# A change to a kernel

A Trainium2 kernel in raw Bass. Each change is traced through the code before it is run; then its result is given, and at the end why.

## The inputs

From the reference program:

~~~python
D_MODEL = 1024
BATCH = 1
SEQ = 512
DEPTH = 2
CHUNK = 64
Q_BLOCK = 128
D_MIX = D_MODEL
N_GROUPS = 4
GROUP_WIDTH = D_MIX // N_GROUPS
HEAD_DIM = 64
GROUP_HEADS = GROUP_WIDTH // HEAD_DIM
MLA_Q_LORA = D_MODEL // 4
MLA_KV_LORA = D_MODEL // 8
MLA_NOPE = HEAD_DIM
MLA_ROPE = HEAD_DIM // 2
MLA_V = HEAD_DIM
ROPE_BASE = 10000.0
DIFF_QK = HEAD_DIM // 2
IDX_HEADS = 8
IDX_DIM = 32
TOPK_MAX = 256
CONV_WIDTH = 3
NUM_BUCKETS = 32
MAX_DISTANCE = 128
N_BIAS_HEADS = 2 * GROUP_HEADS + GROUP_HEADS
NORM_EPS = 1e-6
NEG = -1e30
IN_COLS = sum(w for _, w in IN_SPLITS)
DEPTH_2 = 1
MIX_WIDTH = D_MODEL
N_HEADS = MIX_WIDTH // HEAD_DIM
N_HEADS_B = N_HEADS // 4
N_HEADS_A = N_HEADS - N_HEADS_B
WIDTH_A = N_HEADS_A * HEAD_DIM
WIDTH_B = N_HEADS_B * HEAD_DIM
DILATED_PATTERNS = ((128, 1), (512, 4), (2048, 16))
DIL_BLOCK = 128
MOBA_BLOCK = 256
MOBA_TOPK = 3
MOBA_QCHUNK = 64
N_MEM = 256
CROSS_HEADS = 4
CROSS_HEAD_DIM = D_MODEL // CROSS_HEADS
REL_BUCKETS = 32
def setup_inputs(seed=0):
    out = dict(first_inputs(seed))
    for name, value in second_inputs(seed + 1).items():
        if name != "x":
            out[name + "_2"] = value
    return out
def setup_inputs(seed=0):
    import zlib
    import numpy as np
    out = dict(_drawn_inputs(seed))
    spreads = {}
    factors = {'mla_qa_g': 8.0,
     'mla_kva_g': 7.48,
     'g_out_b_2': 3.321,
     'g_cross_2': 8.0,
     'g_mem_2': 8.0,
     'g_ffn2_2': 3.751}
    for name, (base, spread) in spreads.items():
        noise = np.random.default_rng([zlib.crc32(name.encode()), seed]).standard_normal(out[name].shape)
        drawn = base * np.exp(spread * noise) if base else spread * noise
        out[name] = __import__('jax').numpy.asarray(drawn.astype(out[name].dtype))
    for name, factor in factors.items():
        out[name] = (out[name] * factor).astype(out[name].dtype)
    return out
~~~

## The kernel

This version passes the check below. Parts that the changes do not touch are left out, as marked.

~~~python
from contextlib import ExitStack
import numpy as np
import concourse.bass as bass
from concourse import mybir
P = 128
S = 512
D = 1024
KC = D // P
NT = S // P
NQB = S // P
DEPTH = 2
CHUNK = 64
# ... lines 13 to 15 left out
MEM = 256
# ... lines 17 to 20 left out
RING = 4
SLOT = 8 * P
LAYER_SLOTS = 44
# ... lines 24 to 40 left out
STREAM = ("QI0", "QI1", "KI", "KR", "CQ0", "CQ1", "CKV", "BQ0", "BQ1", "BK0", "BK1", "SQ0", "SQ1", "SK0", "SK1",
          "VT0", "VT1", "VT2", "VT3", "GT0", "GT1", "GT2", "GT3", "UQ", "UK", "UV", "GT4", "GT5", "GT6", "GT7",
          "DB0", "DB1", "DC0", "DC1", "DH0", "DH1") + tuple(f"OUT{c}" for c in range(KC))
# ... lines 44 to 50 stand in the diff
    + tuple(f"OUT{c}" for c in range(KC))
JOB = {name: n for n, name in enumerate(JOBS)}
# ... lines 53 to 56 left out
SLOT_OF = {name: i for i, name in enumerate(TAKE)}
SLOT_JOB = [JOB[{"UQ": "UQ3", "UK": "UQ1", "UV": "UQ3", "KI": "KR"}.get(name, name)] for name in TAKE]
# ... lines 59 to 64 left out
MIX_WINDOWS = (
    ("Q1", "K1", "VT1"),
# ... lines 67 to 75 left out
GROUP_B = 2
MIX_GUESTS = {"Q1": {2: "VN0", 4: "MT0"}, "K1": {4: "MT1"}, "VT1": {4: "MT2"}, "Q2": {1: "VN1", 4: "MT3"},
# ... lines 78 to 85 left out
MIX_JOB = {name: FFN1_JOB + FFN_JOBS + n for n, name in enumerate(MIX_JOBS)}
# ... lines 87 to 124 left out
for _n in range(2, LAYER_SLOTS + 2):
    if is_split(_n):
        PREP.setdefault({RAW[-1] + 1: "UK1", RAW[-1] + 2: "UQ2"}.get(_n, JOBS[SLOT_JOB[half_before(_n)]]), []).append(_n)
# ... lines 128 to 133 left out
LATENT_AT = ((2, 5), (2, 7), (3, 1))
IDX_OF = [[4 * m + g for m, (job, k) in enumerate(IDX_AT) if job == i for g in range(4)] for i in range(len(IDX_JOBS))]
# ... lines 136 to 141 stand in the diff
def step_qb(s):
    return QB_ORDER[s // 2 % 4 if s < B_STEPS else s % 4]
# ... lines 144 to 154 left out
def fill_plan():
    pieces = []
    for name in FILLERS:
# ... lines 158 to 174 left out
END = {name: s for s, fills in enumerate(PLAN) for name, k in fills}
ENDED = [[name for name in FILLERS if END[name] == s] for s in range(FILL_STEPS)]
O_STEP = (10, 18, 22, 26, 32, 34)
# ... lines 178 to 192 left out
Y_HIGH = {0: C_STEP, 1: O_STEP[3] + 1, 2: END["SR0"] + 1, 3: END["SR1"] + 1, 4: O_STEP[4] + 1, 5: O_STEP[5],
          6: max(END["GT6"], END["DH0"]) + 3, 7: max(END["GT7"], END["DH1"]) + 3}
Y_ORDER = sorted(range(KC), key=lambda c: (Y_HIGH[c], c))
# ... lines 196 to 248 left out
def build(nc, x, wstream, params, gains, tab1, tab2, hot1, hot2, rope, ident_in, mem, lines1, lines2, out):
    ctx = ExitStack()
    with ctx:
# ... lines 252 to 259 left out
        def sem(name):
            return ctx.enter_context(nc.semaphore(name))
# ... lines 262 to 265 left out
        turned = [bank("turned0"), bank("turned1")]
# ... lines 267 to 269 left out
        whi = sb("whi", [P, 2, SLOT])
# ... lines 271 to 275 left out
        R = sb("R", [P, S])
        ident = sb("ident", [P, P])
        ones = sb("ones", [P, P])
        prob = sb("prob", [P, 4, S])
        sq = prob
        pT = sb("pT", [P, 4, S])
# ... lines 282 to 292 left out
        ms = sb("ms", [P, 16])
# ... lines 294 to 310 left out
        yhi = over("yhi", "arena", [P, KC, S], at[0])
# ... lines 312 to 332 left out
        wT = pT[0:8, 1, :]
        at[0] = 0
        xnat = view(NT, D)
# ... lines 336 to 359 left out
        wload = [sem(f"wload{s}") for s in range(RING)]
        hi_ready = sem("hi_ready")
        lo_ready, pool_lo_ready = sem("lo_ready"), sem("pool_lo_ready")
# ... lines 363 to 369 stand in the diff
        bias1_masked, zero2_set, gain2_ready = sem("bias1_masked"), sem("zero2_set"), sem("gain2_ready")
        job_done = sem("job_done")
# ... lines 372 to 378 left out
        hh_ready, h_ready = sem("hh_ready"), sem("h_ready")
        last_ready, gnext_ready = sem("last_ready"), sem("gnext_ready")
# ... lines 381 to 386 stand in the diff
        bhi_ready, b_ready, chi_ready, c_ready = sem("bhi_ready"), sem("b_ready"), sem("chi_ready"), sem("c_ready")
        krope_moved, krope_step, kA_ready = sem("krope_moved"), sem("krope_step"), sem("kA_ready")
# ... lines 389 to 399 left out
        x_bank = (proj[0], proj[1], turned[0], turned[1], score[0], score[1], opsum[0], opsum[1])
# ... lines 401 to 420 left out
        B_PARTS = {"BQ0": (bqT, bq_hi, bq_lo), "BK0": (bkT, bk_hi, bk_lo), "BQ1": (bqT, bq_hi, bq_lo), "BK1": (bkT, bk_hi, bk_lo)}
        C_PARTS = {"SQ0": (cqT, cq_hi, cq_lo), "SK0": (ckT, ck_hi, ck_lo), "SQ1": (cqT, cq_hi, cq_lo), "SK1": (ckT, ck_hi, ck_lo)}
        B_NAMES, C_NAMES = list(B_PARTS), list(C_PARTS)
        UNITS = layer_units()
        cbias_users = [a for a, u in enumerate(UNITS) if u[0] == "C" and u[2]]
# ... lines 426 to 439 left out
        def wait_out(eng, L, *names):
            for b in range(2):
                last = max((JOB[name] for name in names if bank_of(L, name) == b), default=None)
                if last is not None:
                    eng.wait_ge(job_free[b], uses(L, JOBS[last]) + 1)
# ... lines 445 to 464 left out
        final_bank = [proj[FINAL_JOB % 2], proj[1 - FINAL_JOB % 2], score[0], score[1], opsum[0], opsum[1], turned[1],
                      proj[FINAL_JOB % 2]]
        def x_turned(eng, c):
            if c < 2:
                eng.wait_ge(job_done, XT_JOB + c + 1)
            else:
                eng.wait_ge(xt_done, c - 1)
        block = ctx.enter_context(nc.Block())
        @block.sync
        def _(sp):
            for n, (tab, hot, heads) in enumerate(((tab1, hot1, N_B1), (tab2, hot2, N_B2))):
                sp.dma_start(tabbuf[0:34, n, 0:heads], tab).then_inc(tab_loaded[n], 16)
# ... lines 477 to 490 stand in the diff
            def load(n, s):
                src = wstream[n] if isinstance(n, int) else wstream[bass.ds(n, 1)].rearrange("a p n -> p (a n)")
                sp.dma_start(ring[:, s, :], src).then_inc(wload[s], 16)
            for L in range(DEPTH):
                for i in range(LAYER_SLOTS):
                    sp.wait_ge(job_done, layer_job(L, JOBS[SLOT_JOB[i]]) + 1)
                    to = L * LAYER_SLOTS + i + RING
                    load(to - to % LAYER_SLOTS + TAKE_FROM[to % LAYER_SLOTS] if to < FFN1_AT else to, i % RING)
            def load_v(n):
                u, block = (stream_of(n) - PAIR_AT - 4 * KC) % 2, stream_of(n) // 2 * 2
                assert (PAIR_AT + 4 * KC) % 2 == 0
                src = bass.AP(wstream.tensor, block * P * SLOT + u * 4 * P, [[SLOT, P], [P * SLOT, 2], [1, 4 * P]])
                sp.dma_start(ring[:, n % RING, :].rearrange("p (b n) -> p b n", b=2), src).then_inc(wload[n % RING], 16)
            def load2(first, last):
                for n in range(first, last):
                    if n + RING < N_SLOTS:
                        slot_used(sp, n)
# ... lines 508 to 511 left out
            def load_ffn(n0, j0):
                with sp.Fori(0, FC // 2) as i:
                    for s in range(4):
                        sp.wait_ge(job_done, i * 4 + (j0 + s + 1))
                        load(i * 4 + (stream_of(n0) + s + RING), s)
                load2(n0 + 2 * FC, n0 + FFN_SLOTS)
            def load_bias2(heads):
                for h in heads:
                    sp.dma_start(bias2[:, h, :], bass.AP(lines2.tensor, h * FW, [[1, P], [1, S]])).then_inc(bias2_loaded, 16)
            load_bias2(range(B2_EARLY))
            load_ffn(FFN1_AT, FFN1_JOB)
            sp.wait_ge(job_done, FFN1_JOB + FFN_JOBS)
            load_bias2(range(B2_EARLY, N_B2))
            sp.dma_start(memnat, mem.rearrange("(t p) d -> p t d", p=P)).then_inc(mem_loaded, 16)
            load2(PAIR_AT, FFN2_AT)
            load_ffn(FFN2_AT, FFN2_JOB)
            for n in range(8):
                t, half = n // 2, n % 2
                sp.wait_ge(onat_ready[half], t + 1)
                sp.dma_start(out[t * P:(t + 1) * P, half * S:(half + 1) * S], onat[:, t, half * S:(half + 1) * S])\
                    .then_inc(out_saved, 16)
            sp.wait_ge(out_saved, 16 * 8)
        @block.gpsimd
        def _(pool):
            pool.memset(ones[:, :], 1.0).then_inc(ones_set, 1)
            pool.memset(halves[:, :], 0.0).then_inc(ones_set, 1)
            pool.memset(mhalf[:, :], -0.5).then_inc(ones_set, 1)
            pool.wait_ge(ones_set, 3)
            pool.memset(halves[0:HD, 0:1], 1.0).then_inc(ones_set, 1)
            pool.memset(halves[HD:P, 1:2], 1.0).then_inc(ones_set, 1)
            def root(n):
                pool.tensor_tensor(ms[:, 0:n], ms[:, 0:n], mhalf[:, 0:n], ALU.pow).then_inc(root_ready, 1)
            def make_low(s, h, count):
                pool.wait_ge(hi_ready, count)
# ... lines 546 to 549 left out
            def add_square(ready, count, c):
# ... lines 551 to 553 left out
                pool.tensor_tensor(sq[:, 3, :], sq[:, 0, :] if c == 1 else sq[:, 3, :], sq_last if c == KC - 1 else sq[:, c % 3, :],
                                   ALU.add).then_inc(sq_added, 1)
# ... lines 556 to 558 left out
            pool.wait_ge(ones_set, 5)
# ... lines 560 to 567 left out
            def layer(L):
# ... lines 569 to 591 left out
                for h in range(4):
                    pool.tensor_tensor(kA[rows, h, :], krope[rows, 0, :], krope[rows, 1, :], ALU.add).then_inc(kA_ready, 1)
                pool.wait_ge(kA_ready, L * 4 + 4)
                def q_rope(h, low):
# ... lines 596 to 600 left out
                    pool.tensor_tensor(qA[rows, h, :], qA[rows, h, :], swq[rows, h, :], ALU.add).then_inc(qA_ready, 1)
                    pool.wait_ge(qA_ready, L * 4 + (h + 1))
                def low_b(name):
                    src, hi, lo = B_PARTS[name]
                    n, pair = B_NAMES.index(name), int(name[2])
                    pool.wait_ge(bhi_ready, L * 4 + (n + 1))
                    pool.tensor_tensor(rounded(lo[:, pair, :]), src[:, pair, :], hi[:, pair, :], ALU.subtract).then_inc(b_ready, 1)
                    pool.wait_ge(b_ready, L * 4 + (n + 1))
                def low_c(name):
                    src, hi, lo = C_PARTS[name]
                    n, pair = C_NAMES.index(name), int(name[2])
                    pool.wait_ge(chi_ready, L * 4 + (n + 1))
                    pool.tensor_tensor(rounded(lo[:, pair, :]), src[:, pair, :], hi[:, pair, :], ALU.subtract).then_inc(c_ready, 1)
                def c_bias(a):
# ... lines 615 to 621 left out
                    pool.tensor_tensor(cbias[:, n % 4, 0:width(qb)], index[:, qb - 1, 0:width(qb)],
                                       rising(bias1[:, 8 + 2 * pair + h, :], width(qb)), ALU.add).then_inc(cbias_ready, 1)
# ... lines 624 to 638 left out
            def add_both(L):
                for c in range(1, KC):
# ... lines 641 to 646 left out
                    pool.tensor_tensor(sqg[0], sqg[0], sqg_of(c), ALU.add).then_inc(sqg_added, 1)
# ... lines 648 to 665 left out
            for s in range(MIX_FILLED):
                if s - 2 in O2_STEP and O2_STEP[s - 2] == GROUP_B - 1:
                    pool.wait_ge(o2sq_ready, GROUP_B)
                    pool.tensor_tensor(o2sqB[:, 0, :], o2sqB[:, 0, :], o2sqB[:, 1, :], ALU.add).then_inc(o2B_added, 1)
                if s - 2 in O2_STEP and O2_STEP[s - 2] > GROUP_B:
# ... lines 671 to 674 left out
                    pool.tensor_tensor(o2sq[:, 0, :], o2sq[:, 0, :], o2sq[:, 1, :], ALU.add).then_inc(o2sq_added, 1)
# ... lines 676 to 685 left out
            norm_root(SPREAD_NO[R_FFN2])
            add_squares(N_FINAL)
# ... lines 688 to 693 stand in the diff
                    j = BIAS_JOB + 2 * n + half
                    if j >= 2:
# ... lines 696 to 700 left out
            for tok in range(NT):
                pe.wait_ge(x_loaded[tok], 16)
                for c in range(KC):
                    if tok == 0 and c < 2:
                        pe.wait_ge(job_free[c], XT_JOB // 2)
                    mm = pe.transpose(x_bank[c][:, tok * P:(tok + 1) * P], xnat[:, tok, c * P:(c + 1) * P], ident[:, :])
                    if tok == NT - 1:
                        mm.then_inc(job_done if c < 2 else xt_done, 1)
            pe.wait_ge(ones_set, 5)
            def add_squares(to, col, chunk, first=False, blocks=NT, weights=None):
                w = ones[:, 0:1] if weights is None else weights
                n = w.shape[1]
                for t in range(blocks):
                    mm = pe.matmul(to[:, col + n * t:col + n * (t + 1)], chunk[:, t * P:(t + 1) * P], w,
                                   start=(first and t == 0), stop=False, skip_group_check=True)
                return mm
            def norm_sum(n):
                pe.wait_ge(sq_added, (n - 1) * (KC - 1) + (KC - 1))
                add_squares(turned[0], 0, sq[:, 3, :], True).then_inc(sum_done, 1)
            def spread_roots(to, factors, rows=P, row0=0, blocks=NT):
                for t in range(blocks):
                    mm = pe.matmul(to[row0:row0 + rows, t * P:(t + 1) * P], ones[:, 0:rows], factors[:, t, :],
                                   start=True, stop=True)
                return mm
            def norm_spread(r):
                pe.wait_ge(spread_ready, r + 1)
                spread_roots(turned[1], spread[0]).then_inc(spread_done, 1)
            def products(b, s, h, blocks, hi, lo, rhs, first=True, last=True, there=None):
                for n, k in enumerate(blocks):
# ... lines 730 to 732 left out
                    for p, (w, v) in enumerate(((whi[:, h, cols], hi), (whi[:, h, cols], lo), (wlo[:, s, cols], hi))):
                        mm = pe.matmul(b, rounded(w), rounded(rhs(v, k)), start=(first and n == 0 and p == 0),
                                       stop=(last and n == len(blocks) - 1 and p == 2))
                return mm
            def chunk_of(v, k):
# ... lines 738 to 743 stand in the diff
                        pe.wait_ge(h_ready, k + 1)
                        for v in (hhi, hlo):
# ... lines 746 to 753 left out
            for L in range(DEPTH):
# ... lines 755 to 777 left out
                def raw_slot(name):
                    i = SLOT_OF[name]
                    pe.wait_ge(wload[i % RING], L * (16 * LAYER_SLOTS // RING) + 16 * (i // RING + 1))
                    return ring[:, i % RING, :]
                def turn_v(n):
# ... lines 783 to 786 left out
                        pe.wait_ge(o_free[n - 2], L * 3 + 1)
                    for t in range(NT):
                        mm = pe.transpose(V_BANK[n][:, t * P:(t + 1) * P], vstage[:, n % 2, t * P:(t + 1) * P], ident[:, :])
# ... lines 790 to 796 stand in the diff
                        mm.then_inc(wi_turned, 1)
                def spread_there(k):
                    if k == SPREAD_CHUNK:
                        if L == 0:
                            pe.wait_ge(xt_out, 1)
# ... lines 802 to 807 left out
                if L == 0:
                    pe.wait_ge(xt_out, 2)
                    pe.wait_ge(xt_out2, 4)
                in_job("KR")
                in_job("CQ0", turn_w)
                def idx_quad(n):
# ... lines 814 to 818 left out
                    for p, (q, k) in enumerate(((idx_hi, idx_hi), (idx_hi, idx_lo), (idx_lo, idx_hi))):
# ... lines 820 to 826 left out
                for n, name in enumerate(IDX_JOBS):
                    for k in range(KC):
# ... lines 829 to 831 left out
                        if (n, k) in LATENT_AT:
                            c = LATENT_AT.index((n, k))
                            pe.wait_ge(latsq_ready, L * 3 + (c + 1))
                            mm = add_squares(turned[0], NT * (c // 2), sq[:, c, :], c == 0)
                            if c == 2:
                                mm.then_inc(latsum_done, 1)
                for k in range(KC):
                    in_chunk("VT0", k)
                    if k == 0:
                        pe.wait_ge(spread_ready, L * LAYER_ROOTS + (R_LATENT + 1))
                        spread_roots(turned[1], spread[0][:, 0:NT, :])
                        spread_roots(turned[0], spread[0][:, NT:2 * NT, :]).then_inc(spread_done, 1)
# ... lines 844 to 857 left out
                def up_v(half):
                    w, b = raw_slot("UV"), opsum[1]
                    pe.wait_ge(up_out, L * 4 + 2 + half)
                    for t in range(2):
                        tok = (2 * half + t) * P
# ... lines 863 to 974 left out
                def out_chunks(c, chunks, wait=False):
# ... lines 976 to 980 left out
                    mm = products(proj[bank_of(L, name)][:, :], i % RING, half_of(i), chunks, yhi, ylo, chunk_of,
                                  first=(chunks[0] == Y_ORDER[0]), last=(chunks[-1] == Y_ORDER[-1]),
                                  there=(lambda k: pe.wait_ge(y_ready, L * KC + (Y_ORDER.index(k) + 1))) if wait else None)
# ... lines 984 to 998 left out
            def h_there(norm):
                def there(k):
# ... lines 1001 to 1003 left out
                    if norm == N_FIRST and k == SUM_CHUNK:
                        pe.wait_ge(sq_added, (norm - 1) * (KC - 1) + (KC - 1))
                        add_squares(turned[0], 0, sq[:, 3, :]).then_inc(sum_done, 1)
                        pe.wait_ge(sqg_ready, DEPTH * (KC - 1) + 1)
                        add_squares(turned[0], NT, sqg_of(KC - 1)).then_inc(sumg_done, 1)
# ... lines 1009 to 1012 left out
            def spread_there(r):
                def there(k):
                    if k == (SPREAD_CHUNK if r != R_FIRST else SPREAD_CHUNK + 1):
                        norm_spread(r)
                        if r == R_FIRST:
                            spread_roots(turned[0], spread[0][:, NT:2 * NT, :]).then_inc(R1_ready, 1)
# ... lines 1019 to 1054 left out
            def kv_chunk(name, k):
# ... lines 1056 to 1068 left out
                else:
                    u, t = n % 2, k // 4
                    kk, tok = 4 * u + k % 4, slice(t * P, (t + 1) * P)
# ... lines 1072 to 1185 left out
            for k in range(KC):
# ... lines 1187 to 1193 left out
                if k == 5:
                    pe.wait_ge(o2sq_ready, KC)
                    add_squares(turned[0], 0, sq[:, 0, :]).then_inc(o2sum_done, 1)
# ... lines 1197 to 1200 left out
            spread_roots(turned[0], spread[0][:, NT:2 * NT, :]).then_inc(spread_done, 1)
# ... lines 1202 to 1261 left out
            for n in range(8):
# ... lines 1263 to 1265 left out
                if n == 1:
                    pe.wait_ge(sq_added, (N_FINAL - 1) * (KC - 1) + (KC - 2))
                    add_squares(turned[0], 0, sq[:, 3, :], True)
                    pe.wait_ge(sq_ready, (N_FINAL - 1) * KC + KC)
                    add_squares(turned[0], 0, sq_last).then_inc(sum_done, 1)
# ... lines 1271 to 1278 left out
        def _(act):
            for t in range(NT):
                act.dma_start(xnat[:, t, :], x[t * P:(t + 1) * P, :]).then_inc(x_loaded[t], 16)
                if t == 0:
                    act.dma_start(ident[:, :], ident_in).then_inc(ident_loaded, 16)
            act.dma_start(par[:, :], params[0]).then_inc(par_loaded, 16)
# ... lines 1285 to 1291 stand in the diff
                    j = BIAS_JOB + 2 * n + half
                    act.wait_ge(job_done, j + 1)
                    act.activation(linebuf[0:heads, n, half * (FW // 2):(half + 1) * (FW // 2)],
                                   proj[j % 2][0:heads, 0:FW // 2], ACT.Copy, scale=-1.0).then_inc(job_free[j % 2], 1)
                square_x(n)
# ... lines 1297 to 1300 left out
            def high(src, dst, ready, scale=1.0):
                act.activation(rounded(dst), src, ACT.Copy, scale=scale).then_inc(ready, 1)
            def make_high(s, h, half=None):
                if half is None:
                    high(ring[:, s, :], whi[:, h, :], hi_ready)
                elif half == 0:
                    act.activation(rounded(whi[:, h, 0:SLOT // 2]), ring[:, s, 0:SLOT // 2], ACT.Copy)
                else:
                    high(ring[:, s, SLOT // 2:SLOT], whi[:, h, SLOT // 2:SLOT], hi_ready)
            def make_high2(n, half=None):
                if half != 1:
                    act.wait_ge(wload[n % RING], 16 * (n // RING + 1))
                    slot_used(act, half_before(n))
                make_high(n % RING, half_of(n), half)
            def high_h(c, gain_ap):
                high(xT[:, c, :], hhi[:, c, :], hh_ready, gain_ap)
            def copy_R(spreads):
                act.wait_ge(spread_done, spreads)
                act.activation(R[:, :], turned[1][:, :], ACT.Copy).then_inc(R_ready, 1)
            def softmax_exp(n, i, W, total=None):
                act.wait_ge(min_ready, n)
                act.activation(prob[:, i, 0:W], prob[:, i, 0:W], ACT.Exp, bias=negmax[:, i:i + 1], scale=-1.0,
                               accum_out=rowsum[:, i:i + 1] if total is None else total).then_inc(exp_ready, 1)
            def copy_turned(g, W, turns, pvs):
                act.wait_ge(turn_done, turns)
# ... lines 1326 to 1337 stand in the diff
                if c >= 4:
                    act.wait_ge(sqg_added, L * (KC - 2) + (c - 3))
# ... lines 1340 to 1342 left out
            for L in range(DEPTH):
# ... lines 1344 to 1346 left out
                def prepare_after(name):
                    for i in PREP.get(name, ()):
                        act.wait_ge(wload[i % RING], L * (16 * LAYER_SLOTS // RING) + 16 * (i // RING + 1))
                        act.wait_ge(job_done, layer_job(L, JOBS[SLOT_JOB[half_before(i)]]) + 1)
                        if i == SLOT_OF["KR"]:
                            at = SLOT_OF["KI"]
                            act.wait_ge(wload[at], L * (16 * LAYER_SLOTS // RING) + 16)
# ... lines 1354 to 1357 left out
                        make_high(i % RING, half_of(i))
                act.wait_ge(wload[1], L * (16 * LAYER_SLOTS // RING) + 16)
                act.wait_ge(job_done, layer_job(L, "QI0"))
                make_high(1, 1)
                if L == 0:
                    act.wait_ge(h_ready, KC)
                    for c in range(4, KC):
                        act.activation(xT[:, c, :], x_bank[c][:, :], ACT.Copy).then_inc(xt_out2, 1)
                copy_R(L * 2 + 1)
                for n, name in enumerate(("QI0", "QI1")):
# ... lines 1368 to 1370 left out
                prepare_after("KR")
# ... lines 1372 to 1376 left out
                wait_out(act, L, "KR")
# ... lines 1378 to 1409 left out
                def copy_up_q(h):
                    name = f"UQ{h}"
                    src = take(name)
                    act.activation(qA[0:96, h, :], src[0:96, :], ACT.Copy, scale=-(96 ** -0.5))
                    act.activation(swq[HD:HD + 32, h, :], src[96:P, :], ACT.Copy, scale=-(96 ** -0.5)).then_inc(job_free[bank_of(L, name)], 1)
# ... lines 1415 to 1445 left out
                for s in range(LAST_STEP):
                    if 2 <= s < FILL_STEPS:
                        for g in step_groups(s - 2):
# ... lines 1449 to 1452 left out
                            act.activation(pT[:, g % 4, 0:W], turned[g % 2][:, 0:W], ACT.Copy).then_inc(turn_out, 1)
# ... lines 1454 to 1500 left out
            act.wait_ge(wload[1], 16 * (FFN1_AT // RING + 1))
# ... lines 1502 to 1504 left out
            def ffn(j0, n0, f, norm):
# ... lines 1506 to 1516 left out
                def prepare_up(i, s):
                    act.wait_ge(wload[(s + 2) % RING], i * 16 + 16 * ((n0 + s + 2) // RING + 1))
# ... lines 1519 to 1536 left out
            def kv_copy(n):
                j = MIX_JOB[f"KV{n}"]
                act.wait_ge(job_done, j + 1)
                if n < KC:
                    dst, src = ckT2[:, n, :], proj[j % 2][:, 0:MEM]
                else:
                    dst = cv2[:, :, (n - KC - 1) * P:(n - KC + 1) * P]
                    src = proj[j % 2][:, :].rearrange("p (t c) -> p t c", c=MEM)
                act.activation(dst, src, ACT.Copy).then_inc(job_free[j % 2], 1)
# ... lines 1546 to 1587 left out
            def square_heads(p):
# ... lines 1589 to 1591 left out
                to = o2sqB[:, p, :] if p < GROUP_B else sq[:, 0, :] if p == KC - 1 else o2sq[:, min(p - GROUP_B, 1), :]
                act.activation(to, yT[:, PAIR_ORDER[p], :], ACT.Square).then_inc(o2sq_ready, 1)
# ... lines 1594 to 1663 left out
            for t in range(NT):
                act.wait_ge(final_turned, 2 * t + 1)
                act.activation(onat[:, t, 0:S], final_bank[2 * t][:, :], ACT.Copy, scale=ms[:, t:t + 1]).then_inc(onat_ready[0], 1)
            act.wait_ge(par_loaded, 16 * (DEPTH + 1))
        @block.vector
        def _(dve):
            def make_low(s, h, count):
                dve.wait_ge(hi_ready, count)
# ... lines 1672 to 1678 left out
            def low_y(count, c, high=yhi2):
                dve.wait_ge(y_hi, count)
                dve.tensor_tensor(rounded(ylo[:, c, :]), yT[:, c, :], high[:, c, :], ALU.subtract).then_inc(y_ready, 1)
            def mean_squares(src, parts):
                for to, src_at, n, size in parts:
                    ins = dve.tensor_scalar(ms[:, to:to + n], src[:, src_at:src_at + n], 1.0 / size, EPS, ALU.mult, ALU.add)
                return ins
            def spread_diag(r, to, columns):
                dve.wait_ge(root_ready, r + 1)
                for i, c in enumerate(columns):
                    ins = dve.tensor_scalar(to[:, i, :], ident[:, :], ms[:, c:c + 1], None, ALU.mult)
                return ins
            def norm(n, r, second):
                second()
                dve.wait_ge(sum_done, n)
                mean_squares(turned[0], ((0, 0, NT, D),)).then_inc(mean_ready, 1)
# ... lines 1695 to 1699 left out
            def row_min(i, W, src, bias):
                dve.tensor_tensor_reduce(prob[:, i, 0:W], src[:, 0:W], bias, 1.0, 3e38, ALU.add, ALU.min,
                                         negmax[:, i:i + 1]).then_inc(min_ready, 1)
            def residual(j_done, j, c, scale):
                dve.wait_ge(job_done, j_done)
                dve.scalar_tensor_tensor(xT[:, c, :], proj[j % 2][:, :], scale, xT[:, c, :], ALU.mult, ALU.add)\
                    .then_inc(job_free[j % 2], 1)
            def scaled(dst, src, factors, scale=1.0):
                if scale == 1.0:
                    return dve.tensor_tensor(dst, src, factors, ALU.mult)
# ... lines 1710 to 1716 stand in the diff
                dve.scalar_tensor_tensor(rounded(hlo[:, c, :]), x_bank[c][:, :], par[:, P_NORM + c:P_NORM + c + 1], hhi[:, c, :],
                                         ALU.mult, ALU.subtract).then_inc(h_ready, 1)
# ... lines 1719 to 1723 left out
            copy_x(3).then_inc(xt_out, 1)
            spread_diag(R_NORM, spread[0], range(NT)).then_inc(spread_ready, 1)
            copy_x(2).then_inc(xt_out, 1)
# ... lines 1727 to 1729 left out
            for L in range(DEPTH):
# ... lines 1731 to 1737 left out
                def out_of(name, dst, scale=1.0):
                    scaled(dst, take(name)[:, :], R[:, :], scale).then_inc(job_free[bank_of(L, name)], 1)
                if L > 0:
                    norm(L, L * LAYER_ROOTS + R_NORM, lambda: make_low(1, 1, L * LAYER_SPLIT + 2))
                for i in range(2):
                    a = P_LAM + 64 * i
                    dve.tensor_tensor_reduce(lamtmp[:, 32 * i:32 * i + 32],
                                             par[:, a:a + 32], par[:, a + 32:a + 64], 1.0, 0.0,
                                             ALU.mult, ALU.add, lam[:, i:i + 1]).then_inc(lam_step, 1)
                dve.wait_ge(R_ready, L + 1)
                def low_idx(n):
                    src = qidxT[:, n, :] if n < 2 else kidxT
                    dve.wait_ge(idx_hi_ready, L * 3 + (n + 1))
                    dve.tensor_tensor(rounded(idx_lo[:, n, :]), src, idx_hi[:, n, :], ALU.subtract).then_inc(idx_lo_ready, 1)
                for n, name in enumerate(("QI0", "QI1")):
                    out_of(name, qidxT[:, n, :])
                    prepare_after(name)
                    if n:
# ... lines 1756 to 1765 stand in the diff
                def topk_half(n):
                    dve.wait_ge(topk_step, L * steps + (3 * n + 3))
# ... lines 1768 to 1777 left out
                for i, name in enumerate(IDX_JOBS):
                    for n in IDX_OF[i]:
# ... lines 1780 to 1785 left out
                        else:
                            dve.wait_ge(idx_added, L * IDX_UNITS + (n - 2))
                            dve.scalar_tensor_tensor(index[:, qb - 1, 0:W], relu[:, n % 4, 0:W], w, index[:, qb - 1, 0:W],
                                                     ALU.mult, ALU.add).then_inc(idx_added, 1)
                    if not IDX_OF[i]:
# ... lines 1791 to 1795 left out
                        mean_squares(turned[0], ((0, 0, NT, 256), (NT, NT, NT, 128))).then_inc(mean_ready, 1)
# ... lines 1797 to 1809 left out
                for n, name in enumerate(B_NAMES[:2]):
                    src, hi, lo = B_PARTS[name]
                    dve.wait_ge(bhi_ready, L * 4 + (n + 1))
                    dve.tensor_tensor(rounded(lo[:, 0, :]), src[:, 0, :], hi[:, 0, :], ALU.subtract).then_inc(b_ready, 1)
# ... lines 1814 to 1839 left out
                def row_scales(s):
# ... lines 1841 to 1843 left out
                    if s < B_STEPS:
# ... lines 1845 to 1849 left out
                        dve.scalar_tensor_tensor(prob[:, i, 0:W], prob[:, i + 1, 0:W], r, prob[:, i, 0:W],
                                                 ALU.mult, ALU.add).then_inc(scaled_ready, 2)
# ... lines 1852 to 1876 left out
                def conv(i, part):
# ... lines 1878 to 1883 left out
                    if part == 1:
                        dve.wait_ge(conv_step, s0 + 1)
                        dve.tensor_scalar(dC[:, i, :], dU[:, i, :], w[2], None, ALU.mult).then_inc(conv_step, 1)
                        for late in (1, 2):
                            dve.wait_ge(conv_step, s0 + (1 + late))
                            dve.scalar_tensor_tensor(dC[:, i, late:S], dU[:, i, 0:S - late], w[2 - late], dC[:, i, late:S],
                                                     ALU.mult, ALU.add).then_inc(conv_step, 1)
                        dve.wait_ge(conv_step, s0 + 4)
                        dve.tensor_tensor(dC[:, i, :], dC[:, i, :], dB[:, i, :], ALU.mult).then_inc(conv_step, 1)
                def subln_mean():
                    dve.scalar_tensor_tensor(beps, bsum, EPS, bsum, ALU.mult, ALU.mult).then_inc(beps_ready, 1)
                    src = take("SS0")
                    dve.wait_ge(beps_ready, L + 1)
                    dve.scalar_tensor_tensor(ms[:, :], src[:, 0:4 * NT], 1.0 / HD, beps, ALU.mult, ALU.add)\
# ... lines 1898 to 1922 left out
                for s in range(LAST_STEP + 1):
                    if 1 <= s <= STEPS:
                        row_scales(s - 1)
                    if s < STEPS:
# ... lines 1927 to 1932 stand in the diff
                    if s == MASK_STEP:
                        mask()
# ... lines 1935 to 1940 left out
                        if name[:2] == "DH":
                            conv(int(name[2]), 1)
# ... lines 1943 to 1951 stand in the diff
                    dve.wait_ge(last_ready, L + 1)
                    dve.scalar_tensor_tensor(gnext[:, :], gain2[:, :], last[:, :], par[:, P_NORM:P_NORM + KC], ALU.mult, ALU.add)\
                        .then_inc(gnext_ready, 1)
                if L == 0:
                    dve.wait_ge(gain2_ready, 1)
                    dve.wait_ge(xt_out2, 4)
# ... lines 1958 to 1967 left out
            def ffn(j0, n0, f, next_norm):
                s0 = split_no(n0)
                def up_jobs(i, first=False):
                    for s in range(2):
# ... lines 1972 to 1974 left out
                        scaled(tmp[:, s, :], proj[j % 2][:, :], R[:, :]).then_inc(job_free[j % 2], 1)
# ... lines 1976 to 1982 left out
                        dve.scalar_tensor_tensor(tmp[:, s, :], tanh[:, s, :], 1.0, tmp[:, s, :], ALU.add, ALU.mult)\
# ... lines 1984 to 1989 left out
                        dve.tensor_tensor(tmp[:, s, :], tmp[:, s, :], R[:, :], ALU.mult).then_inc(inner_done, 1)
# ... lines 1991 to 2018 left out
            dve.tensor_scalar(ms[:, NT:2 * NT], turned[0][:, NT:2 * NT], 1.0 / D, None, ALU.mult).then_inc(meang_step, 1)
# ... lines 2020 to 2107 left out
            mean_squares(turned[0], ((0, 0, NT, 768), (NT, NT, NT, 256))).then_inc(heads_step, 1)
            dve.wait_ge(heads_step, 1)
            dve.reciprocal(ms[:, 2 * NT:3 * NT], ms[:, 0:NT]).then_inc(heads_step, 1)
            dve.wait_ge(heads_step, 2)
            dve.tensor_tensor(ms[:, NT:2 * NT], ms[:, NT:2 * NT], ms[:, 2 * NT:3 * NT], ALU.mult).then_inc(mean_ready, 1)
# ... lines 2113 to 2121 left out
            def residual_heads(c):
                j = MIX_JOB[f"OUT{c}"]
                dve.wait_ge(job_done, j + 1)
                dve.tensor_tensor(tmp[:, c % 2, :], proj[j % 2][:, :], R[:, :], ALU.mult).then_inc(out_step, 1)
                dve.wait_ge(out_step, c + 1)
                dve.tensor_tensor(xT[:, c, :], xT[:, c, :], tmp[:, c % 2, :], ALU.add).then_inc(job_free[j % 2], 1)
# ... lines 2128 to 2143 left out
            def after_cq(c):
                j = MIX_JOB[f"CQ{c}"]
                dve.wait_ge(job_done, j + 1)
                scaled(cqT2[:, c, :], proj[j % 2][:, :], R[:, :], -1.0 / 16).then_inc(job_free[j % 2], 1)
# ... lines 2148 to 2186 left out
            mean_squares(turned[0], ((0, 0, NT, D),)).then_inc(mean_ready, 1)
# ... lines 2188 to 2292 left out
~~~

## The check

Each version is built for the chip and then run in the instruction-level simulator with its race detector on. The run must end, and the outputs must be finite and agree with the reference within bounds. A version can fail by a data race, a semaphore race, a deadlock, NaN or inf, wrong values, a read of memory that it has not written, or a refusal by the build. The simulator fills memory that was never written with NaN and refuses most reads of bytes that still belong to an earlier tile.

## Change 1, to the kernel above

~~~diff
--- before.py
+++ after.py
@@ -44,7 +44,7 @@
 TAKE = ("QI0", "QI1", "KR", "KI", "CQ0", "CQ1", "CKV", "BQ0", "BK0", "VT0", "BQ1", "BK1", "VT1", "UK", "UV", "UQ",
         "GT0", "GT1", "GT2", "GT3", "DB0", "VT2", "DB1", "VT3", "SQ0", "SK0", "SQ1", "SK1", "DC0", "DC1",
         "GT4", "GT5", "DH0", "DH1", "GT6", "GT7") + tuple(f"OUT{c}" for c in range(KC))
-FILLERS = ("BQ1", "VN0", "BK1", "VT1", "UK0", "UQ0", "UK1", "UQ1", "UV0", "UQ2", "UV1", "UQ3", "GT0", "VN1", "GT1", "GT2", "GT3",
+FILLERS = ("BQ1", "VN0", "BK1", "VT1", "UK0", "UQ0", "UK1", "UQ1", "UQ2", "UV0", "UV1", "UQ3", "GT0", "VN1", "GT1", "GT2", "GT3",
            "DB0", "VT2", "DB1", "VN2", "VT3", "SQ0", "SK0", "VN3", "SQ1", "SK1", "SS0", "DC0", "SR0", "DC1", "SR1",
            "GT4", "GT5", "DH0", "DH1", "GT6", "GT7")
 JOBS = ("QI0", "QI1", "KR", "CQ0", "CQ1", "CKV", "BQ0", "BK0", "VT0") + tuple(n for n in FILLERS if n[:2] not in ("VN", "UK", "UV")) \
@@ -136,6 +136,7 @@
 LAYER_SM, LAYER_GR, LAYER_PAIRS = 64, 48, 6
 SUM_CHUNK, SPREAD_CHUNK = 5, 3
 LOW_LAG = 4
+WARM = 9
 STEPS, B_STEPS, C_STEP = 32, 16, 24
 FILL_STEPS = STEPS + 2
 QB_ORDER = (0, 3, 1, 2)
@@ -363,7 +364,7 @@
         part_done = sem("part_done")
         x_loaded = [sem(f"x_loaded{t}") for t in range(NT)]
         ident_loaded, gain_loaded, par_loaded = sem("ident_loaded"), sem("gain_loaded"), sem("par_loaded")
-        xsq_ready, xt_done, xt_out, xt_out2 = sem("xsq_ready"), sem("xt_done"), sem("xt_out"), sem("xt_out2")
+        xsq_ready, xsq2_ready, xt_done, xt_out, xt_out2 = sem("xsq_ready"), sem("xsq2_ready"), sem("xt_done"), sem("xt_out"), sem("xt_out2")
         tab_loaded = [sem("tab1_loaded"), sem("tab2_loaded")]
         ones_set, line_saved = sem("ones_set"), sem("line_saved")
         bias1_loaded, bias2_loaded, mem_loaded = sem("bias1_loaded"), sem("bias2_loaded"), sem("mem_loaded")
@@ -381,6 +382,7 @@
         idx_hi_ready, idx_lo_ready = sem("idx_hi_ready"), sem("idx_lo_ready")
         idx_done = sem("idx_done")
         kw_ready, kidx_out, kidx_moved = sem("kw_ready"), sem("kidx_out"), sem("kidx_moved")
+        wt_ready = sem("wt_ready")
         relu_ready, idx_added = sem("relu_ready"), sem("idx_added")
         topk_step = sem("topk_step")
         mask_ready, cbias_ready = sem("mask_ready"), sem("cbias_ready")
@@ -477,14 +479,16 @@
                 sp.dma_start(hotbuf[0:32, n, :], hot[0:32, :]).then_inc(tab_loaded[n], 16)
                 sp.dma_start(hotbuf[32:34, n, :], hot[32:34, :]).then_inc(tab_loaded[n], 16)
             for s in range(RING):
-                sp.wait_ge(x_loaded[min(s + 1, NT - 1)], 16)
+                if s:
+                    sp.wait_ge(x_loaded[min(s + 1, NT - 1)], 16)
                 sp.dma_start(ring[:, s, :], wstream[TAKE_FROM[s]]).then_inc(wload[s], 16)
             for n, (heads, lines) in enumerate(((N_B1, lines1), (N_B2, lines2))):
                 wait_out2(sp, BIAS_JOB + 2 * n, BIAS_JOB + 2 * n + 1)
                 sp.dma_start(lines, linebuf[0:heads, n, :]).then_inc(line_saved, 16)
             sp.wait_ge(line_saved, 32)
             sp.wait_ge(xt_done, KC - 2)
-            sp.wait_ge(xsq_ready, NT)
+            sp.wait_ge(xsq_ready, 2)
+            sp.wait_ge(xsq2_ready, 2)
             for h in range(N_B1):
                 sp.dma_start(bias1[:, h, :], bass.AP(lines1.tensor, h * FW, [[1, P], [1, S]])).then_inc(bias1_loaded, 16)
             sp.dma_start(ropes[HD:HD + 32, :, :], rope).then_inc(bias1_loaded, 16)
@@ -688,6 +692,9 @@
             norm_root(len(SPREAD_NO) + 2 * DEPTH)
         @block.tensor
         def _(pe):
+            pe.wait_ge(ones_set, 1)
+            for _ in range(WARM):
+                pe.matmul(turned[0][:, 0:P], ones[:, :], ones[:, :], start=True, stop=True)
             for n, heads in enumerate((N_B1, N_B2)):
                 pe.wait_ge(tab_loaded[n], 48)
                 for half in range(2):
@@ -738,6 +745,7 @@
                 return v[:, k, :]
             def first_job(b):
                 pe.wait_ge(job_free[0], XT_JOB // 2 + 1)
+                pe.wait_ge(hi_ready, 1)
                 for k in range(KC + LOW_LAG):
                     if k < KC:
                         cols = slice(k * P, (k + 1) * P)
@@ -790,7 +798,7 @@
                     mm.then_inc(v_turned, 1)
                 def turn_w(k):
                     if k == 4:
-                        wait_out(pe, L, "KR")
+                        pe.wait_ge(wt_ready, L + 1)
                         for t in range(NT):
                             mm = pe.matmul(opsum[0][:, 8 * t:8 * (t + 1)], wT[:, t * P:(t + 1) * P], ident[0:8, 0:8],
                                            start=True, stop=True)
@@ -1285,7 +1293,7 @@
             act.dma_start(gain[:, :], gains).then_inc(gain_loaded, 16)
             def square_x(tok):
                 act.wait_ge(x_loaded[tok], 16)
-                to = (prob, pT)[tok // 2][:, tok % 2 * 2:tok % 2 * 2 + 2, :].rearrange("p a b -> p (a b)")
+                to = prob[:, 2 * tok:2 * tok + 2, :].rearrange("p a b -> p (a b)")
                 act.activation(to, xnat[:, tok, :], ACT.Square, accum_out=ms[:, tok:tok + 1]).then_inc(xsq_ready, 1)
             for n, heads in enumerate((N_B1, N_B2)):
                 for half in range(2):
@@ -1326,12 +1334,11 @@
                 if pvs is not None:
                     act.wait_ge(pv_done, pvs)
                 act.activation(pT[:, g % 4, 0:W], turned[g % 2][:, 0:W], ACT.Copy).then_inc(turn_out, 1)
-            square_x(2)
-            square_x(3)
-            act.wait_ge(wload[0], 16)
-            make_high(0, 0)
             act.wait_ge(par_loaded, 16)
             for c in range(KC):
+                if c == 1:
+                    act.wait_ge(wload[0], 16)
+                    make_high(0, 0)
                 x_turned(act, c)
                 high(x_bank[c][:, :], hhi[:, c, :], hh_ready, par[:, P_NORM + c:P_NORM + c + 1])
             def square_first(L, c):
@@ -1710,7 +1717,12 @@
                 return dve.scalar_tensor_tensor(dst, src, scale, factors, ALU.mult, ALU.mult)
             def copy_x(c):
                 return dve.tensor_copy(xT[:, c, :], x_bank[c][:, :])
-            dve.wait_ge(xsq_ready, NT)
+            for tok in range(2, NT):
+                dve.wait_ge(x_loaded[tok], 16)
+                dve.tensor_tensor_reduce(pT[:, 2 * tok - 4:2 * tok - 2, :].rearrange("p a b -> p (a b)"), xnat[:, tok, :], xnat[:, tok, :],
+                                         1.0, 0.0, ALU.mult, ALU.add, ms[:, tok:tok + 1]).then_inc(xsq2_ready, 1)
+            dve.wait_ge(xsq_ready, 2)
+            dve.wait_ge(xsq2_ready, 2)
             dve.tensor_scalar(ms[:, 0:NT], ms[:, 0:NT], 1.0 / D, EPS, ALU.mult, ALU.add).then_inc(mean_ready, 1)
             for c in range(KC):
                 dve.wait_ge(hh_ready, c + 1)
@@ -1756,10 +1768,10 @@
                         low_idx(0)
                 src = take("KR")
                 scaled(kidxT[32:64, :], src[32:64, :], R[32:64, :]).then_inc(kidx_out, 1)
-                low_idx(1)
-                scaled(wT, src[0:8, :], R[0:8, :], 1.0 / 16)
+                scaled(wT, src[0:8, :], R[0:8, :], 1.0 / 16).then_inc(wt_ready, 1)
                 scaled(krope[HD:HD + 32, 0, :], src[HD:HD + 32, :], R[HD:HD + 32, :])
                 scaled(krope[HD + 32:P, 1, :], src[HD + 32:P, :], R[HD + 32:P, :]).then_inc(job_free[bank_of(L, "KR")], 1)
+                low_idx(1)
                 low_idx(2)
                 b_scale = -(32 ** -0.5)
                 steps = 3 * (1 + TOPK_HALVES)
@@ -1927,6 +1939,9 @@
                         row_mins(s)
                     for name in EARLY[s] if s < FILL_STEPS else ():
                         evict(name)
+                    for n, c in enumerate(Y_ORDER):
+                        if Y_HIGH[c] + 1 == s:
+                            low_y(L * KC + (n + 1), c, yhi)
                     if s < MASK_STEP:
                         for n in TOPK_AT[s]:
                             topk_half(n)
@@ -1943,9 +1958,6 @@
                     for name in ENDED[s] if s < FILL_STEPS else ():
                         if name not in EARLY[s]:
                             evict(name)
-                    for n, c in enumerate(Y_ORDER):
-                        if Y_HIGH[c] + 1 == s:
-                            low_y(L * KC + (n + 1), c, yhi)
                 def next_gain():
                     dve.wait_ge(par_loaded, L * 16 + 32)
                     dve.tensor_scalar(last[:, :], par[:, P_LCOMP:P_LCOMP + 1], 0.0, None, ALU.is_equal).then_inc(last_ready, 1)
~~~

### Trace

1. The diff, hunk by hunk.
 - `FILLERS`: "UQ2" now precedes "UV0".
 - `WARM = 9`; new semaphores `xsq2_ready` and `wt_ready`.
 - sync: ring slot 0 loads without an `x_loaded` wait; the wait before the `bias1` loads becomes `xsq_ready` 2 plus `xsq2_ready` 2.
 - PE: nine matmuls of `ones` into `turned[0][:, 0:128]` after `ones_set` 1; `first_job` waits `hi_ready` 1; `turn_w` waits `wt_ready`, L+1, in place of `wait_out(pe, L, "KR")`.
 - ACT: `square_x` writes only `prob`; the squares of tokens 2 and 3 go; `make_high(0, 0)` moves behind chunk 0's `high`.
 - DVE: tokens 2 and 3 are squared into `pT` and `ms[:, 2:4]`; the `wT` write gains an increment; `low_idx(1)` moves behind the two `krope` writes; `low_y` moves ahead of `topk_half`, the mask, `conv` and the late evictions.

2. FILLERS. `JOBS` drops names starting VN, UK and UV, so its order stays UQ0, UQ1, UQ2, UQ3, and job numbers and banks do not move. Slots: TAKE gives UK=13, UV=14, UQ=15, with slot jobs UQ1, UQ3, UQ3. Does a raw slot get replaced before its last reader? Ring place 14%4=2 is reloaded after UQ3, and both UV0 and UV1 still precede UQ3. UK1 still precedes UQ1. Slot 15 also waits for UQ3. The reuse stays covered.

3. Back-to-back UV0 and UV1 on `opsum[1]`. `up_v(half)` waits `up_out` at L*4+2+half: 2 for UV0 (after UK0, UK1), 3 for UV1 (after UV0). The relative order of UK0, UK1, UV0, UV1 is unchanged, so each count still names the same eviction. Could UV1 in one step block on an eviction queued behind PE work of that step? The evictor lines and the plan's piece sizes are left out; the printed counts show no cycle, and this stays a residual risk. `PREP` for slot 17 sits at "UQ2": its load needs UQ1 done (slot 13), which still comes before UQ2.

4. Warm matmuls. Who writes `ones`? Pool's first memset increments `ones_set` to 1; the next two memsets follow on the same queue. The Trainium skill calls the GpSimd queue strict FIFO, so count 1 is met by the `ones` memset. Operands are [128,128] stationary and moving, with 128 output columns in one bank. `turned[0]` is `x_bank[2]`, whose transposes are issued later on PE and cover all 512 columns over four tokens; the skill says MATMULs complete in program order. Readers wait for `xt_done` behind those transposes. No other engine uses that bank beforehand in the printed lines.

5. Squares. ACT calls `square_x(n)` for n=0,1: `prob[:, 0:2]` and `prob[:, 2:4]`, the same bytes as before, giving `xsq_ready` = 2. DVE tok=2: `pT[:, 0:2, :]`; tok=3: `pT[:, 2:4, :]`; each merges to [128,1024], matching `xnat[:, tok, :]`. Operands 1.0, 0.0, MULT, ADD and an accumulator are the form of the `lam` reduction. Totals land in `ms[:, 2:3]` and `ms[:, 3:4]`. `xsq2_ready` reaches 2, and DVE waits both counts before reading `ms[:, 0:4]`. Both waits that needed `xsq_ready` at NT=4 are rewritten; no printed waiter still asks for 4.

6. Does something overwrite `xnat` while DVE reads it? `bias1` DMAs wait for both square counts and for `xt_done` 6, which orders all transposes. `hhi` is now written by ACT without regard to DVE's squares; its placement is left out, so an overlap with token 2 cannot be shown. `hlo` and `xT` chunks are written by DVE itself afterwards. For `pT`, the next printed toucher is `wT` on DVE, behind the `xsq2_ready` wait. Nothing printed opens a race.

7. Ring slot 0 early. `ring` place 0 has no earlier user, and `wload[0]` gets one 16-count before the layer loads, whose first wait is for a completed job. ACT waits `wload[0]` 16. That closes.

8. `make_high(0, 0)` after chunk 0. Earlier `h_ready` 1 implied `whi[:, 0]` was written, because ACT wrote it first. Now `h_ready` 1 only implies `hh_ready` 1. Does PE read `whi` too soon? `pe.wait_ge(hi_ready, 1)` stands before the k loop, and this is the first `hi_ready` increment. Chunk 0's `high` depends on transposes only, and those precede `first_job`, so no cycle arises. Low-half makers wait on `hi_ready` themselves.

9. `wt_ready`. In L=0 DVE raises it to 1, in L=1 to 2; PE waits L+1. The increment sits on the `wT` write itself. `wait_out` had also covered `krope` and the eviction of KR's bank, but `turn_w` touches only `wT`, `ident` and `opsum[0]`. Is `opsum[0]` free? In L=0, PE waited `xt_out2` 4, covering chunk 6's copy, and hh work precedes it. In L=1, DVE has waited `R_ready` 2, which follows ACT's `copy_R` and so its layer 0 reads. KR's proj bank is still guarded by `job_free`, incremented after the last `src` read.

10. Moved `low_idx(1)`. `idx_lo_ready` still counts 0, 1, 2 in order. The `wT` write no longer follows `idx_hi_ready` L*3+2. In L=1, earlier PE readers of `pT` precede KR's `job_done`, and ACT's `turn_out` copies into `pT` precede those readers. ACT's `wait_out(act, L, "KR")` is now met sooner, not later.

11. Moved `low_y`. It waits `y_hi`, raised by ACT for step `Y_HIGH[c]` = s-1. Could ACT need DVE work now behind `low_y` in step s? Y_HIGH[2] is END["SR0"]+1: SR0 is evicted at END, two DVE steps earlier. Y_HIGH[0]=24 gives s=25; Y_HIGH[1]=27 gives 28; Y_HIGH[5]=34 gives 35, beyond fills. Y 6 and 7 are END+3, so DVE acts at END+4, while the DH evictions are at END; the step of `conv(…, 1)` is left out, with four steps of slack. `row_scales(s-1)` and `row_mins(s)` remain ahead. `y_ready` increments keep Y_ORDER; two `low_y` calls of one step stay in sequence. `ylo` against other users of its bytes is not visible.

12. Weighing: every changed count matches its increments. The riskiest new access is PE's first read of `whi[:, 0, :]`, closed by `pe.wait_ge(hi_ready, 1)`. Left over are a possible step cycle around UV0/UV1 or `low_y`, and an unseen overlay on `xnat`. The forecast is a pass, with deadlock or a race as the smaller possibilities.

Verdict before the run: it passes the check (chance of passing: 80 in 100).

### Result

The version passed the check. It also gave the right result on a Trainium2 chip.

## Why change 1 passed

A near version failed with a data race:

~~~text
RaceCondition: Single-core race (core 0)
READ(whi) without proper synchronization with prior op WRITE(whi) which is Activation instruction #15, but this READ is only synchronized with Activation instructions through #14.
Prior Instruction I-8873 : ACT Activation wait:S[wload0]>=16 out=[dt.float32r@whi_set:[[2048, 128], [1, 1024]]] in=[dt.float32@ring_set:[[4096, 128], [1, 1024]], 0, 1, 0] func=ActivationFunctionType.Copy  update:S[hi_ready]++1
[cut]
~~~

From that version to this one (the hunks that bear on the fault; 6 others are left out):

~~~diff
--- before.py
+++ after.py
@@ -745,4 +746,5 @@
             def first_job(b):
                 pe.wait_ge(job_free[0], XT_JOB // 2 + 1)
+                pe.wait_ge(hi_ready, 1)
                 for k in range(KC + LOW_LAG):
                     if k < KC:
~~~

The place where the change could most easily have broken is PE's first read of `whi[:, 0, :]` in `first_job`. `make_high(0, 0)` used to stand ahead of ACT's whole chunk loop. A wait on `h_ready` 1, which DVE raises only after `hh_ready` 1, therefore also covered the high weights. Now it runs at `c == 1`, behind chunk 0's `high`, so `h_ready` 1 covers ACT only through that earlier instruction. `pe.wait_ge(hi_ready, 1)` before the k loop restores the order, because `make_high` itself increments `hi_ready`.

The near version lacks that line. Its message names the writer: an ACT Copy from `ring` into `whi`, 1024 columns, waiting `wload0` 16 and updating `hi_ready`. That is `make_high(0, 0)`. The read is "only synchronized with Activation instructions through #14", while the write is #15. Instruction #14 is likely chunk 0's `high`, and the reader is likely the first product of `first_job`; the message names neither.

The rule comes from the message and the code: a semaphore raised after one ACT instruction does not cover the next one on that queue. The six other differing hunks are not printed; the note above the diff counts them as not bearing on the fault. Both the simulator and the chip run of this version passed. The near version on a chip is not run.

The trace in hindsight. Step 8 decided it: it saw that `h_ready` 1 had lost the `whi` write and named the wait that closes it.

One side claim there is false: "Chunk 0's `high` depends on transposes only". It also stands behind `act.wait_ge(par_loaded, 16)` and takes its scale from `par`; that is a DMA load, so no cycle follows.

Step 6 is also wrong in part: it says that DVE itself writes the `xT` chunks, but ACT writes chunks 4 to 7 in layer 0. ACT does so after `act.wait_ge(h_ready, KC)`, which DVE raises behind its squares, so no race follows.

Steps 3, 6 and 11 left doubts on left-out lines: the UV0/UV1 step order, the placement of `hhi` against `xnat`, and the DVE step order around `low_y`. The pass settles them for the simulator, and the chip's right result is one run. Step 3's place for slot 17 in `PREP` rests on the left-out `RAW`, and step 2's raw-slot reuse on left-out PE lines.

To carry over. When a producer is moved behind another instruction on its own queue, check each reader whose ordering came from a later semaphore in the old order, and look for a wait on the moved producer's own count.
